# A change to a kernel

A Trainium2 kernel in raw Bass. Each change is traced through the code before it is run; then its result is given, and at the end why.

## The inputs

From the reference program:

~~~python
D_MODEL = 1024
BATCH = 1
SEQ = 512
DEPTH = 1
DEC_BATCH = 8
DEC_SEQ = 1
PAST_LEN = 4096
PAGE_SIZE = 128
MIX_WIDTH = D_MODEL
POOL_WIDTH = MIX_WIDTH // 2
POOL_GROUPS = 4
POOL_GROUP_DIM = POOL_WIDTH // POOL_GROUPS
POOL_WINDOWS = (2, 4, 8, 16)
POOL_BUF = max(POOL_WINDOWS) - 1
MLSTM_WIDTH = MIX_WIDTH - POOL_WIDTH
MLSTM_HEADS = 4
MLSTM_HEAD_DIM = MLSTM_WIDTH // MLSTM_HEADS
MLSTM_CHUNK = 64
N_MEM = 256
CA_HEADS = 4
CA_HEAD_DIM = D_MODEL // CA_HEADS
N_GROUPS = 4
EXPERTS_PER_GROUP = 4
N_EXPERTS = N_GROUPS * EXPERTS_PER_GROUP
TOP_K = 2
D_EXPERT = D_MODEL // 4
ALPHA = (2 * DEPTH) ** 0.25
BETA = (8 * DEPTH) ** -0.25
LN_EPS = 1e-5
GATE_OFF = POOL_WIDTH + 4 * MLSTM_WIDTH
IN_COLS = GATE_OFF + 2 * MLSTM_HEADS
kernel_name = "hymba_pool_mlstm_memxattn_hmoe_step"
F32 = jnp.float32
~~~

The reference program's inputs, by name, type and shape:

~~~text
x_prompt: float32 [1, 512, 1024]
x_sample: float32 [8, 1, 1024]
mem_prompt: float32 [1, 256, 1024]
cache_pool: float32 [1, 8, 15, 512]
state_mlstm_C: float32 [1, 8, 4, 128, 128]
state_mlstm_n: float32 [1, 8, 4, 128]
state_mlstm_m: float32 [1, 8, 4]
cache_mem_k: float32 [1, 8, 256, 4, 256]
cache_mem_v: float32 [1, 8, 256, 4, 256]
emb_ln_g: float32 [1024]
emb_ln_b: float32 [1024]
w_in: float32 [1, 1024, 2568]
b_i: float32 [1, 4]
b_f: float32 [1, 4]
pool_w: float32 [1, 4, 128, 128]
pool_scale: float32 [1, 512]
mlstm_norm_g: float32 [1, 512]
w_out: float32 [1, 1024, 1024]
ln1_g: float32 [1, 1024]
ln1_b: float32 [1, 1024]
ca_wq: float32 [1, 1024, 1024]
ca_wk: float32 [1, 1024, 1024]
ca_wv: float32 [1, 1024, 1024]
ca_wo: float32 [1, 1024, 1024]
ln2_g: float32 [1, 1024]
ln2_b: float32 [1, 1024]
w_gr: float32 [1, 1024, 4]
b_gr: float32 [1, 4]
w_er: float32 [1, 1024, 16]
b_er: float32 [1, 16]
w_gate: float32 [1, 16, 1024, 256]
w_up: float32 [1, 16, 1024, 256]
w_down: float32 [1, 16, 256, 1024]
ln3_g: float32 [1, 1024]
ln3_b: float32 [1, 1024]
~~~

## The kernel

This version passes the check below. Parts that the changes do not touch are left out, as marked.

~~~python
import numpy as np
import concourse.bass as bass
from concourse import mybir
from contextlib import ExitStack
F32 = mybir.dt.float32
BF16 = mybir.dt.bfloat16
U32 = mybir.dt.uint32
I32 = mybir.dt.int32
ALU = mybir.AluOpType
ACT = mybir.ActivationFunctionType
AX = mybir.AxisListType.X
D = 1024
NP_, NS = 512, 8
NTOK = NP_ + NS
NT = 5
TR = NTOK // NT
LAST = NP_ - (NT - 1) * TR
KC = D // 128
H, HD = 4, 128
PW = 512
NPOOL = 15
NM = 256
CE = 256
NE, NG, EG = 16, 4, 4
DE = 256
C = 128
# ... lines 27 to 33 stand in the diff
GRP = [(0, 3 * TR), (3 * TR, 2 * TR)]
COLS = 316
PADC = 16
BIG = -3.0e38
def rows_of(t):
    return LAST if t == NT - 1 else TR
# ... lines 40 to 49 left out
def layer_kernel(nc, a, o):
    (o_xp, o_xs, o_ppool, o_pC, o_pn, o_pm, o_pmk, o_pmv, o_spool, o_sC, o_sn, o_sm) = o
    ctx = ExitStack()
    with ctx:
        def sb(name, shape, dt=F32):
            return ctx.enter_context(nc.sbuf_tensor(name, shape, dt))
        def sem(name):
            return ctx.enter_context(nc.semaphore(name))
# ... lines 58 to 62 left out
        x2_d = dram("x2_d", [NTOK, D])
        lst_d = dram("lst_d", [NE * R, LW], U32)
        acc_d = dram("acc_d", [NTOK + R, D])
        lst_e = lst_d.rearrange("(r e) w -> r e w", e=NE)
        xn = sb("xn", [128, NT, D])
        xT = sb("xT", [128, KC, NTOK])
        wring = sb("wring", [128, WR, KC, 512])
        con = sb("con", [128, COLS])
        gb = sb("gb", [128, 2, D])
# ... lines 72 to 91 left out
        ps = [ctx.enter_context(nc.psum_tensor(f"ps{i}", [128, 512], F32)) for i in range(8)]
        RING_A, RING_D, MBANK = ps[0:3], ps[3:6], ps[6:8]
        ident = con[:, 0:128]
# ... lines 95 to 119 left out
        kw = gb[:, 0, 0:640].rearrange("p (t k) -> p t k", t=NT)
        Cout = gb[:, 1, 0:512].rearrange("p (b k) -> p b k", b=2)
        kvr = view(0, 6144, "p (s m d) -> p s m d", s=3, m=2)
# ... lines 123 to 129 stand in the diff
        xturn = view(9376, NT * D, "p (t k q) -> p t k q", t=NT, k=KC)
        xg = view(6304, 3072, "p (s d) -> p s d", s=3)
        xgT = view(9376, 3072, "p (s k c) -> p s k c", s=3, k=KC)
# ... lines 133 to 139 left out
        ctxs = smp[:, 2048:2304]
        Es = poolw[0:32, 0:2, :].rearrange("p a b -> p (a b)")
        sS = poolw[:, 2, 0:64].rearrange("p (m r) -> p m r", m=2)
# ... lines 143 to 146 left out
        mx4 = sb("mx4", [128, 12])
# ... lines 148 to 150 left out
        dst = sb("dst", [TR, 2, NT], U32)
        tokg = smp[0:TR, 1024:1024 + 2 * LW * NT].rearrange("p (t k w) -> p t k w", t=NT, k=2)
# ... lines 153 to 160 left out
        act_full, act_free, dve_full, dve_free = sem("act_full"), sem("act_free"), sem("dve_full"), sem("dve_free")
        dve_step, act_step, pool_step = sem("dve_step"), sem("act_step"), sem("pool_step")
        mem_in = [sem(f"mem_in{m}") for m in range(2)]
        wk_in = [sem(f"wk_in{q}") for q in range(3)]
        con_in, x_in, gb_in, small_in, cache_in = [sem(s) for s in ("con_in", "x_in", "gb_in", "small_in", "cache_in")]
        wgr_in, st_in, emb_in = sem("wgr_in"), sem("st_in"), sem("emb_in")
        blk_in = [sem(f"blk_in{i}") for i in range(WR)]
# ... lines 168 to 174 stand in the diff
        mb_full, wexp_done, sel_done = sem("mb_full"), sem("wexp_done"), sem("sel_done")
        c_out, un_out, sn_out = [sem(f"c_out{i}") for i in range(2)], sem("un_out"), sem("sn_out")
        sig_done = sem("sig_done")
# ... lines 178 to 183 left out
        hs_var, hs_rstd, hs_ready = sem("hs_var"), sem("hs_rstd"), sem("hs_ready")
        sq2_out, kq_done = sem("sq2_out"), sem("kq_done")
# ... lines 186 to 192 stand in the diff
        mask_ready, dst_ready, lst_zero, lst_out, idx_in = [sem(s) for s in ("mask_ready", "dst_ready", "lst_zero", "lst_out", "idx_in")]
        xg_in = [sem(f"xg_in{i}") for i in range(3)]
# ... lines 195 to 207 left out
        at, used = {}, {}
        def wcols(w, c0, n=512):
            return w[0].rearrange("(k p) c -> p k c", p=128)[:, :, c0:c0 + n]
        BLOCKS = [("wk0", wcols(a["ca_wk"], 0)), ("wk1", wcols(a["ca_wk"], 512)),
# ... lines 212 to 218 left out
        BI = {name: i for i, (name, _) in enumerate(BLOCKS)}
# ... lines 220 to 227 left out
        def add_windows(add, g, link):
            src = uT[:, g]
            for j in range(g + 1):
# ... lines 231 to 234 left out
                src = d
            return ins
        @block.tensor
        def _(pe):
            na, nd = [0], [0]
            def bank_a():
                k = na[0]
                na[0] += 1
                if k >= 3:
                    pe.wait_ge(act_free, k - 2)
                return RING_A[k % 3]
            def bank_d():
                k = nd[0]
                nd[0] += 1
                if k >= 3:
                    pe.wait_ge(dve_free, k - 2)
                return RING_D[k % 3]
# ... lines 252 to 270 left out
            for m in range(2):
                pe.wait_ge(mem_in[m], 16)
                for q in range(2):
# ... lines 274 to 276 left out
                    last.then_inc(act_full, 1)
            pe.wait_ge(act_free, 4)
            for name in ("wk0", "wk1", "wv0", "wv1"):
                w = wring[:, 0] if name == "wk0" else use_block(name)
                for m in range(2):
# ... lines 282 to 289 left out
                    last.then_inc(act_full, 1)
# ... lines 291 to 296 left out
            last.then_inc(dve_full, 1)
            pe.wait_ge(act_free, 8)
            for m in range(2):
                for q in range(2):
                    bk = bank_a()
                    for k in range(4):
                        last = nc.tensor.transpose(bk[:, k * 128:k * 128 + 128], mkn[:, m, (4 * q + k) * 128:(4 * q + k + 1) * 128], ident)
                    last.then_inc(act_full, 1)
            def transpose_x(t, ready):
                pe.wait_ge(ready, t + 1)
                for q in range(2):
                    bk = bank_a()
# ... lines 309 to 314 stand in the diff
            pe.wait_ge(wgr_in, 64)
            for c0, cn in GRP:
                bk = bank_a()
                contract(bk[0:36, 0:cn], lambda k: wg[:, k, :], lambda k: xT[:, k, c0:c0 + cn]).then_inc(act_full, 1)
            project("q", range(4))
            project("k", range(4))
            qk_groups = na[0]
            w = use_block("v")
            for t in range(NT):
                bk = bank_d()
                contract(bk[0:TR, :], lambda k: xT[:, k, t * TR:t * TR + TR], lambda k: w[:, k, :]).then_inc(dve_full, 1)
# ... lines 326 to 335 left out
            nc.tensor.transpose(bk[0:NS, 44:48], frow[:, NP_:NTOK], ident[0:4, 0:4]).then_inc(dve_full, 1)
            at["gcol"] = nd[0]
            pe.wait_ge(act_free, qk_groups)
            for src in (qT, kT):
# ... lines 340 to 342 left out
                last.then_inc(dve_full, 1)
# ... lines 344 to 347 left out
            last.then_inc(dve_full, 1)
# ... lines 349 to 351 left out
            def scores(h):
# ... lines 353 to 481 left out
            pe.wait_ge(act_free, na[0])
            project("wq0", range(4), groups=GRP[1:2])
            project("wq1", range(4), groups=GRP[1:2])
            pe.wait_ge(act_free, na[0])
            for q in range(2):
# ... lines 487 to 489 left out
                last.then_inc(act_full, 1)
            at["sample q"] = na[0]
            project("wq1", range(4), groups=GRP[0:1])
            pe.wait_ge(act_free, na[0])
            NQ = NT * 4
            def attend(n):
# ... lines 496 to 499 left out
                last.then_inc(act_full, 1)
                at["attend", n] = na[0]
            def transpose_probs(n):
                pe.wait_ge(prob_ready, n + 1)
# ... lines 504 to 506 left out
                last.then_inc(act_full, 1)
                at["probs", n] = na[0]
            def context(h, ec, group):
                c0, cn = group
                bk = bank_a()
                for m in range(2):
                    last = mm(bk[:, 0:cn], mv[:, m, h * CE + ec * 128:h * CE + ec * 128 + 128], paT[:, h, m, c0:c0 + cn], start=(m == 0), stop=(m == 1))
                last.then_inc(act_full, 1)
            for n in range(NQ):
                attend(n)
                if n >= 3:
                    transpose_probs(n - 3)
                if n >= 16:
# ... lines 520 to 542 stand in the diff
                for b in samples:
                    n = NS + b
                    pe.wait_ge(kv_in[n % 3], 16 * (n // 3 + 1))
                    for m in range(2):
                        for h in range(4):
                            last = mm(CTX[32 * h:32 * h + 32, 0:CE], paz[:, m, 4 * b + h, :], kvr[:, n % 3, m, h * CE:h * CE + CE],
                                      start=(b + m == 0), stop=(b == NS - 1 and m == 1))
# ... lines 550 to 560 stand in the diff
                at["router", t] = na[0]
            def router_rows(t):
                pe.wait_ge(act_free, at["router", t])
                bk = bank_d()
                nc.tensor.transpose(bk[0:TR, 0:20], lgT[:, t % 2, :], ident[0:20, 0:20]).then_inc(dve_full, 1)
                at["router rows", t] = nd[0]
            def count_choices(n):
                a0, a1 = ROUTED[n]
                pe.wait_ge(mask_ready, n + 1)
                bk = bank_d()
                for t in range(a0, a1 + (a1 == NT)):
                    for i in range(min(t + 1, NT)):
# ... lines 573 to 604 stand in the diff
            def turn_rows(e, s, k):
                if not (isinstance(e, int) and e == 0):
# ... lines 607 to 609 left out
                for q in range(2):
                    for j in range(4):
                        kk = 4 * q + j
                        last = nc.tensor.transpose(ps[q][:, j * C:j * C + C], xg[:, s, kk * 128:kk * 128 + 128], ident)
# ... lines 614 to 677 left out
        def _(sp):
            def block_load(i):
                if i >= WR:
                    sp.wait_ge(*used[i - WR])
                sp.dma_start(wring[:, i % WR], BLOCKS[i][1]).then_inc(blk_in[i % WR], 16)
            def kv_load(n):
                if n >= 3:
                    if n - 3 < NS:
                        sp.wait_ge(k_used, n - 2)
                    else:
                        sp.wait_ge(v_used, n - 3 - NS + 1)
                sp.dma_start(kvr[:, n % 3], kv_src[n].rearrange("(m p) h e -> p m (h e)", p=128)).then_inc(kv_in[n % 3], 16)
# ... lines 690 to 696 left out
            for q in range(4):
                sp.dma_start(wring[:, 0, 2 * q:2 * q + 2, :], BLOCKS[0][1][:, 2 * q:2 * q + 2, :]).then_inc(wk_in[q] if q < 3 else blk_in[0], 16)
            block_load(1)
            xp = a["x_prompt"][0]
            for t in range(NT):
                sp.dma_start(xn[0:rows_of(t), t, :], xp[t * TR:t * TR + rows_of(t), :]).then_inc(x_in, 16)
            sp.dma_start(xn[LAST:TR, NT - 1, :], a["x_sample"][:, 0, :]).then_inc(x_in, 16)
            sp.dma_start(gb[:, 0, :], a["emb_ln_g"].partition_broadcast(128)).then_inc(emb_in, 16)
            sp.dma_start(gb[:, 1, :], a["emb_ln_b"].partition_broadcast(128)).then_inc(emb_in, 16)
            block_load(2)
            sp.dma_start(cache, a["cache_pool"][0].rearrange("b r c -> (b r) c")).then_inc(cache_in, 16)
            for i in range(3, BI["wc0"] + 1):
                block_load(i)
# ... lines 710 to 716 stand in the diff
                    sp.wait_ge(kq_done, b - 3)
# ... lines 718 to 730 stand in the diff
                sp.wait_ge(*used[NB - WR + e])
                expert_load(e, e)
# ... lines 733 to 743 left out
            with sp.If(over > 0):
                sp.wait_ge(gu_full, NE)
                sp.wait_ge(lst_out, 16 * 2 * NT)
                sp.wait_ge(y_full, NE)
                with sp.Fori(0, NE) as e:
# ... lines 749 to 752 left out
                    for c in range(1, NCH):
# ... lines 754 to 757 left out
                        sp.dma_start(list1.bitcast(U32).unsqueeze(1), lst_e[c * C:c * C + C, bass.ds(e, 1), :]).then_inc(ov_idx, 16)
                sp.wait_ge(ov_go, NE * (NCH - 1) + 1)
            for s in range(3):
# ... lines 761 to 772 stand in the diff
            for i in range(2):
                sp.wait_ge(c_store[i], 16 * BUF.count(i))
            for i in range(2):
                sp.wait_ge(c_out[i], 64)
# ... lines 777 to 779 left out
            sp.wait_ge(sn_out, 16)
        @block.scalar
        def _(act):
            nf = [0]
            steps = [0]
            A = nc.scalar.activation
            def full():
                k = nf[0]
                nf[0] += 1
                act.wait_ge(act_full, k + 1)
                return RING_A[k % 3]
            def link(ins):
                steps[0] += 1
                ins.then_inc(act_step, 1)
                act.wait_ge(act_step, steps[0])
            act.dma_start(con[:, :], a["consts"]).then_inc(con_in, 16)
            for m in range(2):
                for q in range(2):
                    bk = full()
                    A(memT[:, 4 * q:4 * q + 4, m * 128:m * 128 + 128], bk[:, :].rearrange("p (k c) -> p k c", k=4), ACT.Copy).then_inc(act_free, 1)
            for name, dstn in (("k", mkn), ("v", mv)):
                for hf in range(2):
                    for m in range(2):
                        bk = full()
                        A(dstn[:, m, hf * 512:hf * 512 + 512], bk[:, :], ACT.Copy).then_inc(act_free, 1)
                        act.wait_ge(act_free, nf[0])
                        out = (o_pmk if name == "k" else o_pmv)[0, 0].rearrange("(m p) h e -> p m (h e)", p=128)
                        act.dma_start(out[:, m, hf * 512:hf * 512 + 512], dstn[:, m, hf * 512:hf * 512 + 512]).then_inc(mk_out if name == "k" else mv_out, 16)
            for m in range(2):
                for q in range(2):
                    bk = full()
                    A(mkT[:, 4 * q:4 * q + 4, m * 128:m * 128 + 128], bk[:, :].rearrange("p (k c) -> p k c", k=4), ACT.Copy).then_inc(act_free, 1)
            def take_x(t):
                for q in range(2):
                    bk = full()
                    A(xT[:, 4 * q:4 * q + 4, t * TR:t * TR + TR], bk[:, 0:4 * TR].rearrange("p (k c) -> p k c", k=4), ACT.Copy).then_inc(act_free, 1)
# ... lines 816 to 884 left out
            for g in range(4):
                for c0, cn in GRP:
                    bk = full()
                    A(mixT[:, g, c0:c0 + cn], bk[:, 0:cn], ACT.Copy, scale=colv[:, g:g + 1]).then_inc(act_free, 1)
# ... lines 889 to 897 left out
            for q in range(2):
                bk = full()
                A(qs2[:, q * 512:q * 512 + 512], bk[0:NS, :], ACT.Copy).then_inc(act_free, 1)
            take_queries(1, GRP[0:1])
            def take_context(h, ec, group, samples):
                c0, cn = group
                bk = full()
                cn -= samples
                A(ctxT[:, 2 * h + ec, c0:c0 + cn], bk[:, 0:cn], ACT.Copy).then_inc(act_free, 1)
            def take_probs(n):
# ... lines 908 to 932 stand in the diff
                    act.wait_ge(dve_full, at["router rows", t - 2])
                A(lgT[:, t % 2, :], bk[0:20, 0:TR], ACT.Identity, bias=colv[0:20, 10:11]).then_inc(act_free, 1)
            def route_exp(n):
                r = rt[:, ROUTED[n][0]:ROUTED[n][1], :]
# ... lines 937 to 951 stand in the diff
                A(xgT[:, s, 0:4, :], ps[0][:, :].rearrange("p (k c) -> p k c", k=4), ACT.Copy).then_inc(xgT_act, 1)
            def expert_exp(e, s):
# ... lines 954 to 956 left out
                A(sgm[:, 0, :], GU[s][:, 0:2 * C], ACT.Exp, scale=-1.0).then_inc(sgm_ready, 1)
            def expert_out(e, s, k):
# ... lines 959 to 962 left out
                A(ysb[:, s, 0:512], ps[4][:, :], ACT.Copy, scale=gate3[:, s:s + 1]).then_inc(y_act, 1)
# ... lines 964 to 966 left out
            for t in range(NT):
                A(xn[0:TR, t, :], xn[0:TR, t, :], ACT.Copy, scale=ALPHA).then_inc(xa_ready, 1)
                act.wait_ge(xa_ready, t + 1)
                act.dma_start(acc_d[t * TR:t * TR + TR, :], xn[0:TR, t, :]).then_inc(acc_out, 16)
# ... lines 971 to 1003 left out
        def _(dve):
            V = nc.vector
            nf = [0]
            steps = [0]
            def full():
                k = nf[0]
                nf[0] += 1
                dve.wait_ge(dve_full, k + 1)
                return RING_D[k % 3]
            def link(ins):
                steps[0] += 1
                ins.then_inc(dve_step, 1)
                dve.wait_ge(dve_step, steps[0])
# ... lines 1017 to 1056 left out
            for t in range(NT):
                bk = full()
                src = bk[0:TR, :].rearrange("p (h c) -> p h c", h=H)
# ... lines 1060 to 1203 left out
            head_norm2(3)
            carried(6)
            take_heads(3)
# ... lines 1207 to 1219 stand in the diff
                    dve.wait_ge(dve_free, nf[0])
                    if q == 0:
                        statistics(t, 0)
                norm(t, signal, first_known=True)
            dve.wait_ge(gb_in, 32)
            residual(0, x1_ready)
            carried(7)
            residual(1, x1_ready)
            bk = full()
            ck = P[0:NS, 10964:10964 + 512]
            link(V.tensor_tensor(v4(ck), v4(bk[0:NS, :]), b4(sg8[:, 16:20]), ALU.mult))
            V.tensor_tensor(vsn, vsn, ck, ALU.add).then_inc(dve_free, 1)
            dve.wait_ge(dve_free, nf[0])
# ... lines 1233 to 1245 left out
            residual(2, x1_ready)
            bk = full()
            for h in range(H):
                last = V.scalar_tensor_tensor(mixT[:, 4 + h, NP_:NTOK], bk[:, h * NS:h * NS + NS], colv[:, 4 + h:5 + h], sgT[:, h, NP_:NTOK], ALU.mult, ALU.mult)
            last.then_inc(dve_free, 1)
            residual(3, x1_ready)
            residual(4, x1_ready)
            NQ = NT * 4
# ... lines 1254 to 1267 stand in the diff
                V.tensor_reduce(mx4[0:TR, n % 4:n % 4 + 1], RING_A[k % 3][0:TR, 0:NM], AX, ALU.max, negate=True).then_inc(nmax_done, 1)
# ... lines 1269 to 1298 stand in the diff
                r, T = rt[:, a0:a1, :], a1 - a0
                one = {name: r[:, :, 88 + i:89 + i] for i, name in enumerate(("gmax", "m1", "m2", "acc", "pg", "xx"))}
                return r, T, one
            def choose(n):
                r, T, one = routing(n)
                gmax, m1, m2, acc = one["gmax"], one["m1"], one["m2"], one["acc"]
                g, e16, gx, og, o1, o2, ein = [r[:, :, lo:hi] for lo, hi in ((0, 4), (4, 20), (20, 24), (24, 28), (28, 32), (32, 36), (36, 40))]
                O1, O2, tmp = [r[:, :, lo:lo + 16].rearrange("p t (g j) -> p t g j", g=NG) for lo in (40, 56, 72)]
                sc4 = lambda x: x.broadcast_to([TR, T, 4])
                by_group = lambda x: x.unsqueeze(3).broadcast_to([TR, T, NG, EG])
                by_expert = lambda x: x.unsqueeze(2).broadcast_to([TR, T, NG, EG])
                rank = con[0:TR, 312:316].unsqueeze(1).broadcast_to([TR, T, 4])
                def first_of(x):
                    link(V.tensor_tensor(x, x, rank, ALU.mult))
                    link(V.tensor_reduce(acc, x, AX, ALU.max))
                    link(V.tensor_tensor(x, x, sc4(acc), ALU.is_equal))
                link(V.tensor_reduce(gmax, g, AX, ALU.max))
                V.tensor_tensor(gx, g, sc4(gmax), ALU.subtract).then_inc(rt_dve, 1)
                link(V.tensor_tensor(og, g, sc4(gmax), ALU.is_equal))
                first_of(og)
                link(V.tensor_tensor(tmp, e16.rearrange("p t (g j) -> p t g j", g=NG), by_group(og), ALU.mult))
                link(V.tensor_reduce(ein, tmp.rearrange("p t g j -> p t j g"), AX, ALU.add))
                link(V.tensor_reduce(m1, ein, AX, ALU.max))
                link(V.tensor_tensor(o1, ein, sc4(m1), ALU.is_equal))
                first_of(o1)
                link(V.scalar_tensor_tensor(ein, o1, BIG, ein, ALU.mult, ALU.add))
                link(V.tensor_reduce(m2, ein, AX, ALU.max))
                V.tensor_tensor(one["xx"], m2, m1, ALU.subtract).then_inc(rt_dve, 1)
                link(V.tensor_tensor(o2, ein, sc4(m2), ALU.is_equal))
                first_of(o2)
                V.tensor_tensor(O1, by_group(og), by_expert(o1), ALU.mult)
                link(V.tensor_tensor(O2, by_group(og), by_expert(o2), ALU.mult))
                a0, a1 = ROUTED[n]
                V.tensor_tensor(Mb16[:, a0:a1, :], r[:, :, 40:56], r[:, :, 56:72], ALU.add).then_inc(mask_ready, 1)
            def gates(n):
                r, T, one = routing(n)
                pg, xx = one["pg"], one["xx"]
                g1, g2 = [tokg[:, ROUTED[n][0]:ROUTED[n][1], k, 1:2] for k in range(2)]
                dve.wait_ge(rt_act, 2 * n + 2)
                link(V.tensor_reduce(pg, r[:, :, 20:24], AX, ALU.add))
                link(V.scalar_tensor_tensor(pg, xx, 1.0, pg, ALU.add, ALU.mult))
                link(V.reciprocal(g1, pg))
                link(V.tensor_tensor(g2, g1, xx, ALU.mult))
            def list_rows(n):
                a0, a1 = ROUTED[n]
                r, T, one = routing(n)
                bk = full()
                base = con[0:TR, 296:312].unsqueeze(1).broadcast_to([TR, T, NE])
                tmp = r[:, :, 72:88]
                last = V.scalar_tensor_tensor(tmp, bk[0:TR, a0 * NE:a1 * NE].rearrange("p (t e) -> p t e", t=T), float(NE), base, ALU.mult, ALU.add)
                if a1 == NT:
                    last = V.tensor_reduce(most[0:1, :], bk[0:1, NT * NE:(NT + 1) * NE], AX, ALU.max)
                last.then_inc(dve_free, 1)
                dve.wait_ge(dve_free, nf[0])
                both = r[:, :, 40:72].rearrange("p t (k e) -> p t k e", k=2)
                link(V.tensor_tensor(both, both, tmp.unsqueeze(2).broadcast_to([TR, T, 2, NE]), ALU.mult))
# ... lines 1355 to 1376 stand in the diff
            def expert_in(e, s):
                dve.wait_ge(xgT_full, e * 2 + 2)
                V.tensor_copy(xgT[:, s, 4:8, :], ps[1][:, :].rearrange("p (k c) -> p k c", k=4)).then_inc(xgT_dve, 1)
            def expert_hidden(e, s):
                dve.wait_ge(sgm_ready, e + 1)
                x = sgm[:, 0, :]
                V.tensor_scalar(x, x, 1.0, None, ALU.add).then_inc(hsteps, 1)
                dve.wait_ge(hsteps, e * 3 + 1)
                V.reciprocal(x, x).then_inc(hsteps, 1)
# ... lines 1386 to 1389 left out
            def expert_out(e, s, k):
# ... lines 1391 to 1394 left out
                V.tensor_scalar(ysb[:, s, 512:D], ps[5][:, :], gate3[:, s:s + 1], None, ALU.mult).then_inc(y_dve, 1)
# ... lines 1396 to 1450 left out
        def _(pool):
            G = nc.gpsimd
            steps = [0]
            def link(ins):
                steps[0] += 1
                ins.then_inc(pool_step, 1)
                pool.wait_ge(pool_step, steps[0])
# ... lines 1458 to 1472 left out
            def norm_rstd():
                x = rstd[0:TR, pows[0] % NT:pows[0] % NT + 1]
                pows[0] += 1
                pool.wait_ge(var_ready, pows[0])
                link(G.tensor_scalar(x, agg[0:TR, 1:2], LN_EPS, None, ALU.add))
                G.tensor_tensor(x, x, half[0:TR, 0:1], ALU.pow).then_inc(rstd_ready, 1)
# ... lines 1479 to 1569 left out
            def norm_vectors(gname, bname):
                pool.dma_start(gb[:, 0, :], a[gname][0].partition_broadcast(128)).then_inc(gb_in, 16)
                pool.dma_start(gb[:, 1, :], a[bname][0].partition_broadcast(128)).then_inc(gb_in, 16)
# ... lines 1573 to 1580 left out
            norm_rstd()
            update_state(7)
            norm_rstd()
            head_rstd(4, NS, H)
            for t in range(3):
# ... lines 1586 to 1591 stand in the diff
                pool.wait_ge(kv_in[b % 3], 16 * (b // 3 + 1))
                pool.wait_ge(qb_in[b % 4], 16 * (b // 4 + 1))
                x = kvr[:, b % 3]
                G.tensor_tensor(x, x, qb[:, b % 4:b % 4 + 1].broadcast_to([128, 2, D]), ALU.mult).then_inc(kq_done, 1)
# ... lines 1596 to 1616 stand in the diff
            pool.wait_ge(x2_out, 16 * NT)
            def gather(e):
# ... lines 1619 to 1621 left out
                pool.indirect_dma_start(out=xg[:, s, :], out_offset=None, in_=x2_d,
                                        in_offset=bass.IndirectOffsetOnAxis(ap=lists[:, e, 0:1].bitcast(U32), axis=0)).then_inc(xg_in[s], 16)
            def set_gate(e):
# ... lines 1625 to 1627 left out
                G.tensor_copy(gate3[:, e % 3:e % 3 + 1], lists[:, e, 1:2]).then_inc(gate_set, 1)
            def scatter(e):
# ... lines 1630 to 1635 left out
                pool.indirect_dma_start(out=acc_d, out_offset=bass.IndirectOffsetOnAxis(ap=lists[:, e, 2:3].bitcast(U32), axis=0),
                                        in_=ysb[:, e % 3, :], in_offset=None, compute_op=ALU.add).then_inc(y_out[e % 3], 16)
# ... lines 1638 to 1643 stand in the diff
                scatter_of = e - 5
                if scatter_of >= 0:
# ... lines 1646 to 1652 left out
            with pool.If(over > 0):
                pool.wait_ge(xgT_full, 2 * NE)
                pool.wait_ge(y_out[(NE - 1) % 3], 16 * ((NE - 1) // 3 + 1))
                def step(i, done):
                    G.tensor_tensor(turn[:, i:i + 1], turn[:, 3:4], turn[:, 3:4], ALU.mult).then_inc(done, 1)
                step(0, ov_turn)
                step(1, ov_back)
                step(2, ov_go)
                with pool.Fori(0, NE * (NCH - 1)) as n:
                    pool.wait_ge(ov_idx, n * 16 + 16)
                    step(0, ov_turn)
                    pool.indirect_dma_start(out=xg[:, 0, :], out_offset=None, in_=x2_d,
                                            in_offset=bass.IndirectOffsetOnAxis(ap=list1[:, 0:1].bitcast(U32), axis=0)).then_inc(ov_x, 16)
                    pool.wait_ge(ov_yc, n + 1)
                    step(1, ov_back)
                    pool.indirect_dma_start(out=acc_d, out_offset=bass.IndirectOffsetOnAxis(ap=list1[:, 2:3].bitcast(U32), axis=0),
# ... lines 1669 to 1678 stand in the diff
    import concourse.bacc as bacc
    from concourse.bass_utils import run_bass_kernel_spmd
# ... lines 1681 to 1686 left out
    outs = [nc.dram_tensor(f"out_{i}", shape, F32, kind="ExternalOutput").ap() for i, shape in enumerate(_OUTS)]
# ... lines 1688 to 1690 left out
~~~

## The check

Each version is built for the chip and then run in the instruction-level simulator with its race detector on. The run must end, and the outputs must be finite and agree with the reference within bounds. A version can fail by a data race, a semaphore race, a deadlock, NaN or inf, wrong values, a read of memory that it has not written, or a refusal by the build. The simulator fills memory that was never written with NaN and refuses most reads of bytes that still belong to an earlier tile.

## Change 1, to the kernel above

~~~diff
--- before.py
+++ after.py
@@ -27,7 +27,7 @@
 NCH = -(-NTOK // C)
 R = NCH * C
 WR = 3
-ROUTED = [(0, 3), (3, 4), (4, NT)]
+ROUTED = [(0, 2), (2, 3), (3, 4), (4, NT)]
 LW = 3
 ALPHA = 2.0 ** 0.25
 LN_EPS = 1e-5
@@ -123,7 +123,7 @@
         qcT = view(6304, 4160, "p (k c) -> p k c", k=KC)
         paT = view(10464, 4160, "p (h m c) -> p h m c", h=4, m=2)
         Er = view(14830, 1024, "p (s m) -> p s m", s=4)
-        qb = wring[:, 2].rearrange("p k c -> p (k c)").rearrange("p (s d) -> p s d", d=D)
+        qb = xT.rearrange("p k c -> p (k c)")[:, 0:4 * D].rearrange("p (s d) -> p s d", d=D)
         paz = view(14830, 2048, "p (m r c) -> p m r c", m=2, r=32)
         ctxT = mixT
         dnr = view(0, 6144, "p (s f d) -> p s f d", s=3, f=2)
@@ -168,7 +168,7 @@
         x0_ready, x1_ready, x2_ready, x3_ready = sem("x0_ready"), sem("x1_ready"), sem("x2_ready"), sem("x3_ready")
         x3_centred, x3_scaled, x4_ready, x_out = sem("x3_centred"), sem("x3_scaled"), sem("x4_ready"), sem("x_out")
         var_ready, rstd_ready = sem("var_ready"), sem("rstd_ready")
-        out_done = sem("out_done")
+        out_done, beta_out = sem("out_done"), sem("beta_out")
         mk_out, mv_out = sem("mk_out"), sem("mv_out")
         memset_done = sem("memset_done")
         rows_act, rows_dve = sem("rows_act"), sem("rows_dve")
@@ -186,7 +186,7 @@
         qb_in = [sem(f"qb_in{i}") for i in range(4)]
         kv_in = [sem(f"kv_in{i}") for i in range(3)]
         k_used, v_used = sem("k_used"), sem("v_used")
-        nmax_done, prob_ready = sem("nmax_done"), sem("prob_ready")
+        nmax_done, inv_done, prob_ready = sem("nmax_done"), sem("inv_done"), sem("prob_ready")
         s_nmax, s_exp, s_prob, paz_zero = sem("s_nmax"), sem("s_exp"), sem("s_prob"), sem("paz_zero")
         x2_out, x2_turned, ctx_copied = sem("x2_out"), sem("x2_turned"), sem("ctx_copied")
         rt_act, rt_dve = sem("rt_act"), sem("rt_dve")
@@ -309,6 +309,7 @@
                     for k in range(4):
                         last = nc.tensor.transpose(bk[:, k * TR:k * TR + TR], xn[0:TR, t, (4 * q + k) * 128:(4 * q + k + 1) * 128], ident[0:TR, 0:TR])
                     last.then_inc(act_full, 1)
+                at["x2 rows", t] = na[0]
             for t in range(NT):
                 transpose_x(t, x0_ready)
             pe.wait_ge(act_free, na[0])
@@ -520,23 +521,27 @@
                     pe.wait_ge(act_free, at["probs", 11])
                     for g in (2 * (n - 16), 2 * (n - 16) + 1):
                         context(g // 2, g % 2, GRP[0])
+            contexts_early = na[0]
             for n in range(NQ - 3, NQ):
                 transpose_probs(n)
-            pe.wait_ge(k_used, NS)
-            bk = bank_d()
-            for m in range(2):
-                last = nc.tensor.transpose(bk[0:32, m * 128:m * 128 + 128], sS[:, m, :], ident)
-            last.then_inc(dve_full, 1)
-            at["sample scores"] = nd[0]
             pe.wait_ge(act_free, at["probs", NQ - 1])
             for g in range(8):
                 context(g // 2, g % 2, GRP[1])
-            pe.wait_ge(s_prob, 1)
-            bk = bank_d()
-            for m in range(2):
-                last = nc.tensor.transpose(bk[:, m * 32:m * 32 + 32], Es[:, m * 128:m * 128 + 128], ident[0:32, 0:32])
-            last.then_inc(dve_full, 1)
-            at["sample probs"] = nd[0]
+            contexts_late = na[0]
+            def transpose_sample_scores():
+                pe.wait_ge(k_used, NS)
+                bk = bank_d()
+                for m in range(2):
+                    last = nc.tensor.transpose(bk[0:32, m * 128:m * 128 + 128], sS[:, m, :], ident)
+                last.then_inc(dve_full, 1)
+                at["sample scores"] = nd[0]
+            def transpose_sample_probs():
+                pe.wait_ge(s_prob, 1)
+                bk = bank_d()
+                for m in range(2):
+                    last = nc.tensor.transpose(bk[:, m * 32:m * 32 + 32], Es[:, m * 128:m * 128 + 128], ident[0:32, 0:32])
+                last.then_inc(dve_full, 1)
+                at["sample probs"] = nd[0]
             CTX = MBANK[0]
             def sample_context(samples):
                 pe.wait_ge(dve_free, at["sample probs"])
@@ -550,11 +555,11 @@
                     last.then_inc(v_used, 1)
             def transpose_context():
                 pe.wait_ge(ctx_copied, 1)
-                bk = bank_d()
+                bk = bank_a()
                 for ec in range(2):
                     last = nc.tensor.transpose(bk[:, ec * 256:ec * 256 + 128], ctxs[:, ec * 128:ec * 128 + 128], ident)
-                last.then_inc(dve_full, 1)
-                at["sample context"] = nd[0]
+                last.then_inc(act_full, 1)
+                at["sample context"] = na[0]
             def router(t):
                 bk = bank_a()
                 contract(bk[0:20, 0:TR], lambda k: wr[:, k, :], lambda k: xT[:, k, t * TR:t * TR + TR]).then_inc(act_full, 1)
@@ -573,32 +578,39 @@
                         last = mm(bk[0:TR, t * NE:t * NE + NE], (trib if i == t else onesb)[:, :], Mb16[:, i, :],
                                   start=(i == 0), stop=(i == min(t, NT - 1)))
                 last.then_inc(dve_full, 1)
-            pe.wait_ge(act_free, na[0])
+            pe.wait_ge(act_free, contexts_early)
             WC = ("wc0", "wc1")
             for t in range(NT):
+                if t == 2:
+                    pe.wait_ge(act_free, contexts_late)
                 if t == NT - 1:
-                    pe.wait_ge(dve_free, at["sample context"])
+                    pe.wait_ge(act_free, at["sample context"])
                 rows_project(t, WC[0:1], ctxT)
                 if t >= 2:
                     router_rows(t - 2)
+                if t == 1:
+                    transpose_sample_probs()
                 if t >= 1:
                     transpose_x(t - 1, x2_ready)
                 rows_project(t, WC[1:2], ctxT)
+                if t == 0:
+                    transpose_sample_scores()
+                if 1 <= t < NT - 1:
+                    sample_context(((0, 1, 2), (3, 4, 5), (6, 7))[t - 1])
                 if t >= 1:
-                    pe.wait_ge(act_free, na[0])
+                    pe.wait_ge(act_free, at["x2 rows", t - 1])
                     router(t - 1)
-                if t < 3:
-                    sample_context(((0, 1, 2), (3, 4, 5), (6, 7))[t])
-                if t == 2:
+                if t == NT - 2:
+                    count_choices(0)
                     transpose_context()
-            count_choices(0)
+            count_choices(1)
             router_rows(NT - 2)
             transpose_x(NT - 1, x2_ready)
             pe.wait_ge(act_free, na[0])
             router(NT - 1)
-            count_choices(1)
+            count_choices(2)
             router_rows(NT - 1)
-            count_choices(2)
+            count_choices(3)
             pe.wait_ge(dve_free, nd[0])
             GU = [ps[2], ps[3], ps[6]]
             YB = [ps[4], ps[5]]
@@ -710,7 +722,8 @@
             sp.wait_ge(act_full, at["pool"])
             for n in range(3):
                 kv_load(n)
-            sp.wait_ge(*used[BI["wq0"]])
+            block_load(BI["wc1"])
+            sp.wait_ge(*used[BI["wq1"]])
             sp.wait_ge(sq2_out, 16)
             for b in range(NS):
                 if b >= 4:
@@ -718,13 +731,13 @@
                 sp.dma_start(qb[:, b % 4], sq2_d[b].partition_broadcast(128)).then_inc(qb_in[b % 4], 16)
                 if b >= 2:
                     kv_load(b + 1)
-            sp.wait_ge(kq_done, NS)
-            block_load(BI["wc1"])
+            kv_load(NS + 1)
+            kv_load(NS + 2)
             sp.wait_ge(*used[NB - WR])
             expert_load(0, 0)
-            for n in range(NS + 1, 2 * NS):
+            for n in range(NS + 3, 2 * NS):
                 kv_load(n)
-            sp.wait_ge(dve_full, at["sample context"])
+            sp.wait_ge(v_used, NS)
             for e in range(3):
                 down_load(e, e)
             for e in (1, 2):
@@ -761,12 +774,8 @@
                 sp.wait_ge(y_out[s], 16 * (6 if s == 0 else 5))
             for t in range(NT):
                 sp.dma_start(xn[0:TR, t, :], acc_d[t * TR:t * TR + TR, :]).then_inc(x3_in[t], 16)
-            for t in range(NT):
-                if t < NT - 1:
-                    sp.wait_ge(x3_ready, t + 1)
-                else:
-                    sp.wait_ge(x4_ready, 1)
-                sp.dma_start(o_xp[0, t * TR:t * TR + rows_of(t), :], xn[0:rows_of(t), t, :]).then_inc(x_out, 16)
+            sp.wait_ge(x4_ready, 1)
+            sp.dma_start(o_xp[0, (NT - 1) * TR:NP_, :], xn[0:LAST, NT - 1, :]).then_inc(x_out, 16)
             sp.dma_start(o_xs.rearrange("b one d -> (b one) d"), xn[LAST:TR, NT - 1, :]).then_inc(x_out, 16)
             sp.wait_ge(x_out, 16 * (NT + 1))
             sp.wait_ge(out_done, 16 * 2)
@@ -908,25 +917,30 @@
                 t, h = divmod(n, 4)
                 bk = full()
                 A(paT[:, h, :, t * TR:t * TR + TR], bk[:, 0:2 * TR].rearrange("p (m c) -> p m c", m=2), ACT.Copy).then_inc(act_free, 1)
+            def scale_probs(n):
+                act.wait_ge(inv_done, n + 1)
+                s = n % 4
+                A(Er[0:TR, s, :], Er[0:TR, s, :], ACT.Copy, scale=mx4[0:TR, 8 + s:9 + s]).then_inc(prob_ready, 1)
             NQ = NT * 4
             act.wait_ge(c_store[1], 16 * BUF.count(1))
             for n in range(NQ):
                 bk = full()
                 act.wait_ge(nmax_done, n + 1)
                 A(Er[0:TR, n % 4, :], bk[0:TR, 0:NM], ACT.Exp, bias=mx4[0:TR, n % 4:n % 4 + 1], accum_out=mx4[0:TR, 4 + n % 4:5 + n % 4]).then_inc(act_free, 1)
+                if n >= 1:
+                    scale_probs(n - 1)
                 if n >= 3:
                     take_probs(n - 3)
                 if n >= 16:
                     for g in (2 * (n - 16), 2 * (n - 16) + 1):
                         take_context(g // 2, g % 2, GRP[0], 0)
+            scale_probs(NQ - 1)
             for n in range(NQ - 3, NQ):
                 take_probs(n)
-            for g in range(4):
+            for g in range(8):
                 take_context(g // 2, g % 2, GRP[1], NS)
             act.wait_ge(s_nmax, 1)
             A(Es, RING_D[(at["sample scores"] - 1) % 3][0:32, 0:NM], ACT.Exp, bias=mx4[0:32, 0:1], accum_out=mx4[0:32, 4:5]).then_inc(s_exp, 1)
-            for g in range(4, 8):
-                take_context(g // 2, g % 2, GRP[1], NS)
             def take_router(t):
                 bk = full()
                 if t >= 2:
@@ -937,15 +951,40 @@
                 for i, x in enumerate((r[:, :, 20:24], r[:, :, 93:94])):
                     act.wait_ge(rt_dve, 2 * n + i + 1)
                     A(x, x, ACT.Exp).then_inc(rt_act, 1)
-            for t in range(NT):
-                if t == NT - 1:
-                    route_exp(0)
-                take_x(t)
+            def take_sample_context():
+                bk = full()
+                assert nf[0] == at["sample context"]
+                for ec in range(2):
+                    src = bk[:, ec * 256:ec * 256 + 128].rearrange("p (h r) -> p h r", h=4)[:, :, 0:32:4]
+                    last = A(ctxT.rearrange("p (h e) c -> p h e c", e=2)[:, :, ec, NP_:NTOK], src, ACT.Copy)
+                last.then_inc(act_free, 1)
+            def turn_x(t):
                 act.wait_ge(x2_ready, t + 1)
                 A(xturn[0:TR, t], xn[0:TR, t, :].rearrange("p (q k) -> p k q", k=KC), ACT.Copy).then_inc(x2_turned, 1)
-                take_router(t)
-            route_exp(1)
+                act.wait_ge(x2_turned, t + 1)
+                act.dma_start(x2_d[t * TR:t * TR + TR, :], xturn[0:TR, t].rearrange("p k q -> p (k q)")).then_inc(x2_out, 16)
+            act.wait_ge(kq_done, NS)
+            for t in range(NT):
+                take_x(t)
+                if t < NT - 1:
+                    turn_x(t)
+                if t == NT - 3:
+                    act.wait_ge(v_used, NS)
+                    act.wait_ge(sn_out, 16)
+                    A(ctxs, MBANK[0][:, 0:CE], ACT.Copy).then_inc(ctx_copied, 1)
+                if t == NT - 2:
+                    take_router(t)
+                    route_exp(1)
+                elif t == NT - 1:
+                    take_router(t)
+                    turn_x(t)
+                else:
+                    take_router(t)
+                if t == NT - 3:
+                    take_sample_context()
+                    route_exp(0)
             route_exp(2)
+            route_exp(3)
             GU = [ps[2], ps[3], ps[6]]
             def expert_in(e, s):
                 act.wait_ge(xgT_full, e * 2 + 1)
@@ -1207,13 +1246,11 @@
             def take_logits(t):
                 bk = full()
                 V.tensor_copy(rt[:, t, 0:20], bk[0:TR, 0:20]).then_inc(dve_free, 1)
-            def residual(t, signal, logits=False):
+            def residual(t, signal, between=()):
                 for q in range(2):
-                    if q == 1 and logits:
-                        take_logits(t - 2)
-                        if t == NT - 1:
-                            dve.wait_ge(dve_free, nf[0])
-                            choose(0)
+                    if q == 1:
+                        for step in between:
+                            step()
                     bk = full()
                     x = xn[0:TR, t, q * 512:q * 512 + 512]
                     V.scalar_tensor_tensor(x, x, ALPHA, bk[0:TR, :], ALU.mult, ALU.add).then_inc(dve_free, 1)
@@ -1254,14 +1291,11 @@
             def finish_probs(n):
                 dve.wait_ge(act_free, at["attend", n])
                 s = n % 4
-                link(V.reciprocal(mx4[0:TR, 8 + s:9 + s], mx4[0:TR, 4 + s:5 + s]))
-                V.tensor_scalar(Er[0:TR, s, :], Er[0:TR, s, :], mx4[0:TR, 8 + s:9 + s], None, ALU.mult).then_inc(prob_ready, 1)
+                V.reciprocal(mx4[0:TR, 8 + s:9 + s], mx4[0:TR, 4 + s:5 + s]).then_inc(inv_done, 1)
             def sample_scores(b):
                 dve.wait_ge(kq_done, b + 1)
                 V.tensor_reduce(sS[:, :, 4 * b:4 * b + 4], kvr[:, b % 3].rearrange("p m (h e) -> p m h e", h=4), AX, ALU.add).then_inc(k_used, 1)
-            sample_scores(0)
-            sample_scores(1)
-            later = (2, 5, 8, 11, 14, 17)
+            later = (8, 10, 12, 14, 16, 18)
             for n in range(NQ):
                 k = at["attend", n] - 1
                 dve.wait_ge(act_full, k + 1)
@@ -1269,30 +1303,24 @@
                 if n >= 1:
                     finish_probs(n - 1)
                 if n in later:
-                    sample_scores(2 + later.index(n))
+                    sample_scores(later.index(n))
             finish_probs(NQ - 1)
-            bk = full()
-            assert nf[0] == at["sample scores"]
-            V.tensor_reduce(mx4[0:32, 0:1], bk[0:32, 0:NM], AX, ALU.max, negate=True).then_inc(s_nmax, 1)
-            dve.wait_ge(s_exp, 1)
-            V.reciprocal(mx4[0:32, 8:9], mx4[0:32, 4:5]).then_inc(dve_free, 1)
-            dve.wait_ge(dve_free, nf[0])
-            V.tensor_scalar(Es, Es, mx4[0:32, 8:9], None, ALU.mult).then_inc(s_prob, 1)
-            bk = full()
-            dve.wait_ge(paz_zero, 1)
-            for m in range(2):
-                diag = paz[:, m].rearrange("p r c -> p (r c)")[:, 0:32 * 32:33]
-                last = V.tensor_copy(diag, bk[:, m * 32:m * 32 + 32])
-            last.then_inc(dve_free, 1)
-            def take_sample_context():
-                dve.wait_ge(v_used, NS)
-                dve.wait_ge(sn_out, 16)
-                V.tensor_copy(ctxs, MBANK[0][:, 0:CE]).then_inc(ctx_copied, 1)
+            sample_scores(NS - 2)
+            sample_scores(NS - 1)
+            def sample_softmax():
                 bk = full()
-                assert nf[0] == at["sample context"]
-                for ec in range(2):
-                    src = bk[:, ec * 256:ec * 256 + 132].rearrange("p (h r) -> p h r", h=4)[:, :, 0:32:4]
-                    last = V.tensor_copy(ctxT.rearrange("p (h e) c -> p h e c", e=2)[:, :, ec, NP_:NTOK], src)
+                assert nf[0] == at["sample scores"]
+                V.tensor_reduce(mx4[0:32, 0:1], bk[0:32, 0:NM], AX, ALU.max, negate=True).then_inc(s_nmax, 1)
+                dve.wait_ge(s_exp, 1)
+                V.reciprocal(mx4[0:32, 8:9], mx4[0:32, 4:5]).then_inc(dve_free, 1)
+                dve.wait_ge(dve_free, nf[0])
+                V.tensor_scalar(Es, Es, mx4[0:32, 8:9], None, ALU.mult).then_inc(s_prob, 1)
+            def take_sample_probs():
+                bk = full()
+                dve.wait_ge(paz_zero, 1)
+                for m in range(2):
+                    diag = paz[:, m].rearrange("p r c -> p (r c)")[:, 0:32 * 32:33]
+                    last = V.tensor_copy(diag, bk[:, m * 32:m * 32 + 32])
                 last.then_inc(dve_free, 1)
             def routing(n):
                 a0, a1 = ROUTED[n]
@@ -1355,22 +1383,27 @@
                 link(V.tensor_reduce(r[:, :, 89:91], both, AX, ALU.add))
                 V.tensor_copy(dst[:, :, a0:a1], r[:, :, 89:91].rearrange("p t k -> p k t")).then_inc(dst_ready, 1)
             dve.wait_ge(gb_in, 64)
-            for t in range(NT):
-                if t == 3:
-                    take_sample_context()
-                residual(t, x2_ready, logits=t >= 2)
+            def choose_now(n):
+                dve.wait_ge(dve_free, nf[0])
+                choose(n)
+            residual(0, x2_ready)
+            sample_softmax()
+            residual(1, x2_ready, between=(take_sample_probs,))
+            residual(2, x2_ready, between=(lambda: take_logits(0),))
+            residual(3, x2_ready, between=(lambda: take_logits(1), lambda: choose_now(0)))
             gates(0)
             list_rows(0)
-            take_logits(NT - 2)
-            dve.wait_ge(dve_free, nf[0])
-            choose(1)
+            residual(4, x2_ready, between=(lambda: take_logits(2), lambda: choose_now(1)))
             gates(1)
             list_rows(1)
-            take_logits(NT - 1)
-            dve.wait_ge(dve_free, nf[0])
-            choose(2)
+            take_logits(NT - 2)
+            choose_now(2)
             gates(2)
             list_rows(2)
+            take_logits(NT - 1)
+            choose_now(3)
+            gates(3)
+            list_rows(3)
             link(V.tensor_scalar(most[:, :], most[:, :], float(C), None, ALU.is_gt))
             V.tensor_copy(flag[0:1, 0:1], most[:, :]).then_inc(flag_ready, 1)
             GU = [ps[2], ps[3], ps[6]]
@@ -1586,6 +1619,7 @@
                 norm_rstd()
             pool.wait_ge(x1_ready, NT)
             norm_vectors("ln2_g", "ln2_b")
+            pool.dma_start(o_xp[0, 0:(NT - 1) * TR, :], a["ln3_b"][0].partition_broadcast((NT - 1) * TR)).then_inc(beta_out, 16)
             pool.wait_ge(act_free, at["sample q"])
             pool.dma_start(sq2_d, qs2).then_inc(sq2_out, 16)
             for b in range(NS):
@@ -1596,21 +1630,21 @@
             pool.wait_ge(sq2_out, 16)
             pool.wait_ge(act_free, at["probs", 4 * NT - 1])
             G.memset(paz, 0.0).then_inc(paz_zero, 1)
-            for t in range(NT):
-                norm_rstd()
-                pool.wait_ge(x2_turned, t + 1)
-                pool.dma_start(x2_d[t * TR:t * TR + TR, :], xturn[0:TR, t].rearrange("p k q -> p (k q)")).then_inc(x2_out, 16)
-            norm_vectors("ln3_g", "ln3_b")
             for w in (0, 2):
                 G.iota(tokg[:, :, :, w].bitcast(I32), pattern=[[TR, NT], [0, 2]], base=0, channel_multiplier=1).then_inc(tok_ready, 1)
             pool.wait_ge(tok_ready, 2)
-            for t in range(NT):
-                for n, (a0, a1) in enumerate(ROUTED):
-                    if t == a0:
-                        pool.wait_ge(dst_ready, n + 1)
-                for k in range(2):
-                    pool.indirect_dma_start(out=lst_d, out_offset=bass.IndirectOffsetOnAxis(ap=dst[:, k, t:t + 1], axis=0),
-                                            in_=tokg[:, t, k, :].bitcast(U32), in_offset=None).then_inc(lst_out, 16)
+            def scatter_lists(n):
+                pool.wait_ge(dst_ready, n + 1)
+                for t in range(*ROUTED[n]):
+                    for k in range(2):
+                        pool.indirect_dma_start(out=lst_d, out_offset=bass.IndirectOffsetOnAxis(ap=dst[:, k, t:t + 1], axis=0),
+                                                in_=tokg[:, t, k, :].bitcast(U32), in_offset=None).then_inc(lst_out, 16)
+            for t in range(NT - 1):
+                norm_rstd()
+            scatter_lists(0)
+            norm_rstd()
+            for n in range(1, len(ROUTED)):
+                scatter_lists(n)
             pool.wait_ge(lst_out, 16 * 2 * NT)
             pool.dma_start(lists.bitcast(U32), lst_e[0:C, :, :]).then_inc(idx_in, 16)
             pool.wait_ge(idx_in, 16)
@@ -1638,6 +1672,7 @@
             for e in range(3):
                 gather(e)
                 set_gate(e)
+            norm_vectors("ln3_g", "ln3_b")
             for e in range(3, NE + 2):
                 if e < NE:
                     gather(e)
@@ -1669,10 +1704,10 @@
                                             in_=ysb[:, 0, :], in_offset=None, compute_op=ALU.add).then_inc(ov_out, 16)
                     pool.wait_ge(ov_out, n * 16 + 16)
                     step(2, ov_go)
+            pool.wait_ge(beta_out, 16)
             for t in range(NT - 1):
                 pool.wait_ge(x3_scaled, t + 1)
-                x = xn[0:TR, t, :]
-                G.tensor_tensor(x, x, gb[0:TR, 1, :], ALU.add).then_inc(x3_ready, 1)
+                pool.dma_start(o_xp[0, t * TR:t * TR + TR, :], xn[0:TR, t, :], accum_op=ALU.add).then_inc(x_out, 16)
 _OUTS = [(1, 512, 1024), (8, 1, 1024), (1, 1, 15, 512), (1, 1, 4, 128, 128), (1, 1, 4, 128), (1, 1, 4),
          (1, 1, 256, 4, 256), (1, 1, 256, 4, 256), (1, 8, 15, 512), (1, 8, 4, 128, 128), (1, 8, 4, 128), (1, 8, 4)]
 def kernel(**inputs):
~~~

### Trace

1. The diff, in order.
 - ROUTED: three groups become four.
 - `qb` moves from `wring` slot 2 into `xT`.
 - New semaphores `beta_out`, `inv_done`.
 - PE: sample transposes become functions; the sample-context transpose moves from RING_D to RING_A; the projection loop is reordered.
 - SP: `wc1` loads earlier, kv loads 9 and 10 come earlier, `down_load` waits `v_used`, fewer final stores.
 - ACT: scales probabilities, copies `ctxs`, takes the sample context with a new slice, turns x and stores `x2_d`.
 - DVE: `later` changes, softmax pieces move between residuals.
 - Pool: beta preload, iota earlier, list scatters split, accumulating DMA stores.

2. RING_D order. PE produces: rows 0 (wc0, wc1), sample scores; rows 1 wc0, sample probs, rows 1 wc1; rows 2 wc0, logits 0, rows 2 wc1; rows 3 wc0, logits 1, rows 3 wc1, counts 0; rows 4 wc0, logits 2, rows 4 wc1; counts 1, logits 3, counts 2, logits 4, counts 3. DVE consumes: `residual(0)`, `sample_softmax()`, `residual(1, ... take_sample_probs)`, `residual(2 ... take_logits(0))`, `residual(3 ... take_logits(1), choose_now(0))`, `list_rows(0)`, `residual(4 ... take_logits(2), choose_now(1))`, and then the tail. The sequences agree item by item.

3. RING_A order. PE: x 0, router 0, x 1, router 1, x 2, router 2, context transpose, x 3, router 3, x 4, router 4. ACT at t = 2 = NT-3: `take_x(2)`, `turn_x(2)`, the `ctxs` copy (not a ring bank), `take_router(2)`, `take_sample_context()`, `route_exp(0)`. The order matches, and the assert on `at["sample context"]` agrees.

4. Is there a cycle at t = 3? PE's `count_choices(0)` needs `mask_ready` 1, from `choose(0)` inside `residual(3)`, which waits nothing from ACT's exponentials. `transpose_context` needs `ctx_copied`, whose ACT wait `v_used, NS` is met by `sample_context((6, 7))`, issued earlier on PE. `gates(0)` waits `rt_act` 2, which ACT reaches after the context transpose, and PE needs nothing from `gates(0)` before that. Pool does four `norm_rstd`, then waits `dst_ready` 1, given by `list_rows(0)` before `residual(4)` needs the fifth. No cycle.

5. `qb` in `xT`: 4*1024 = 4096 of 8*520 = 4160 columns, so it fits. SP waits `used[BI["wq1"]]` before the first qb load, after PE's last printed projection from `xT`. ACT's next writes follow `act.wait_ge(kq_done, NS)`, so Pool's reads are finished. The setting of `used` is left out; no printed line contradicts that reading.

6. kv ring: `kv_load(9)` needs `k_used` 7 and `kv_load(10)` needs 8. DVE runs scores 0 to 5 at n = 8, 10, ..., 18 and 6, 7 after the loop, with no wait on those loads. `kv_load(11)` needs `v_used` 1, given at t = 1. `down_load` over `kvr` waits `v_used` 8, PE's last value read. Closed.

7. Probability scaling. For n = 0, ACT's exponential gives `act_free`, DVE's reciprocal gives `inv_done` 1, and `scale_probs(0)` runs at iteration 1. Could the reciprocal for n = 4 overwrite `mx4[8]` while scaling 0 still reads it? It waits for exponential 4, which follows `take_probs(0)`, which needs PE's transpose, which waits `prob_ready` 1. Closed; the same chain protects slot 0 of `Er`.

8. Early projection. `contexts_early` covers eight GRP[0] contexts, columns 0 to 311, tiles 0 to 2. t = 2 waits `contexts_late`, and t = 4 waits the sample context. Columns suffice.

9. The sample context slice. What rows does CTX hold? Scores sit at index 4b+h (`sS[:, :, 4 * b:4 * b + 4]`). The diagonal copy uses `[:, 0:32 * 32:33]` on r = 32, c = 32, so `paz[:, m, r, c]` is nonzero only where r = c. The matmul writes `CTX[32 * h:32 * h + 32]` with stationary `paz[:, m, 4 * b + h, :]`. As a matmul computes lhsT.T @ rhs (the Trainium skill, TensorE page), its only nonzero output row is 32h + 4b + h = 33h + 4b. For h = 1, b = 0 that is row 33; for h = 3, b = 7, row 127.

10. After the transpose these rows are columns of `bk`. The removed line took `ec * 256 + 132` split with h=4: 33 columns per head, picking 33h + 4b. The added line is `bk[:, ec * 256:ec * 256 + 128].rearrange("p (h r) -> p h r", h=4)[:, :, 0:32:4]`: 32 per head, picking 32h + 4b. For h = 0 both pick 4b. For h = 1, b = 0 it picks column 32, row 32 of CTX: index c = 0 in head 1's block. Head 1 contributes only at c = 4b+1, so the element is a sum of zeros times values. For h = 2 and 3 the same: c = 4b never equals 4b'+h with h in 1 to 3. Could the ctxs copy or the transpose shift rows? `ctxs` is a straight copy of `MBANK[0][:, 0:CE]` and the transpose uses `ident`; neither shifts. So heads 1, 2 and 3 of all eight sample tokens receive exact zero context, finite and initialised.

11. Does it reach an output? `ctxT[..., NP_:NTOK]` feeds the last row tile's projection, the residual, routing and `o_xs`. Three quarters of the cross-attention contribution disappears for every sample token, and its routing may change as well.

12. The output stores: Pool's four and SP's two give 96 on `x_out`, the awaited `16 * (NT + 1)`. The accumulate is issued from Pool, which the Trainium skill's DMA page requires, and `beta_out` orders the preload first. The iota's earlier place in `smp` depends on left-out lines.

13. Weighing: ring orders, waits and reuse traced here close. The 32-column stride in `take_sample_context` is certain on every schedule and yields zeros, not NaN, and no race. The forecast is wrong values in the sample outputs.

Verdict before the run: it gives wrong values (chance of passing: 4 in 100).

### Result

The version failed with a semaphore race.

~~~text
SemaphoreRace: SP (I-2817) increments semaphore 130:x_out from 64 to 80 and is not ordered after Pool (I-5483)'s wait for it >= 64, which can be met by Pool (I-5462) (incremented it to 16), Pool (I-5464) (incremented it to 32), Pool (I-5466) (incremented it to 48), Pool (I-5468) (incremented it to 64) and also by Pool (I-5464) (incremented it to 32), Pool (I-5466) (incremented it to 48), Pool (I-5468) (incremented it to 64) and this update: on hardware the wait may pass after either.
~~~

## Trying a fix

Semaphore 130, `x_out`, takes four increments of 16 from Pool's accumulating stores and two from SP's stores. I-5483 is Pool's wait for at least 64; no printed Pool line waits on `x_out`, so it is likely a closing wait over Pool's own DMAs. SP's I-2817 follows only `x4_ready`, neither that wait nor all four Pool stores, so three Pool stores plus one SP store also make 64. Moving Pool's stores onto SP's semaphore set this off; step 12 checked only the total, 96. Each engine's stores need separate counting. `beta_out` can count SP's pair without another semaphore, provided SP first waits for the preload's 16. Separately, step 10's 32-column stride misses rows 33h + 4b; the 132-column slice must return.

~~~diff
--- before.py
+++ after.py
@@ -776,7 +776,9 @@
                 sp.dma_start(xn[0:TR, t, :], acc_d[t * TR:t * TR + TR, :]).then_inc(x3_in[t], 16)
             sp.wait_ge(x4_ready, 1)
-            sp.dma_start(o_xp[0, (NT - 1) * TR:NP_, :], xn[0:LAST, NT - 1, :]).then_inc(x_out, 16)
-            sp.dma_start(o_xs.rearrange("b one d -> (b one) d"), xn[LAST:TR, NT - 1, :]).then_inc(x_out, 16)
-            sp.wait_ge(x_out, 16 * (NT + 1))
+            sp.wait_ge(beta_out, 16)
+            sp.dma_start(o_xp[0, (NT - 1) * TR:NP_, :], xn[0:LAST, NT - 1, :]).then_inc(beta_out, 16)
+            sp.dma_start(o_xs.rearrange("b one d -> (b one) d"), xn[LAST:TR, NT - 1, :]).then_inc(beta_out, 16)
+            sp.wait_ge(beta_out, 16 * 3)
+            sp.wait_ge(x_out, 16 * (NT - 1))
             sp.wait_ge(out_done, 16 * 2)
             for i in range(2):
@@ -956,5 +958,5 @@
                 assert nf[0] == at["sample context"]
                 for ec in range(2):
-                    src = bk[:, ec * 256:ec * 256 + 128].rearrange("p (h r) -> p h r", h=4)[:, :, 0:32:4]
+                    src = bk[:, ec * 256:ec * 256 + 132].rearrange("p (h r) -> p h r", h=4)[:, :, 0:32:4]
                     last = A(ctxT.rearrange("p (h e) c -> p h e c", e=2)[:, :, ec, NP_:NTOK], src, ACT.Copy)
                 last.then_inc(act_free, 1)
~~~

Only Pool's four stores now raise `x_out`, so 64 means all four. SP's increments of `beta_out` follow the preload counted by Pool's wait for 16; SP then awaits 48 there and 64 on `x_out`. No semaphore is added. The restored slice reads at most column 127 of each transposed half. Remaining risks are a left-out use of these semaphores and a later fault hidden by the race; the printed orders make passing likely. Chance of passing: 80 in 100.

The patched version stopped with an error in the simulator.

~~~text
RuntimeError: Attempt to update semaphore #134 beta_out but it's being used by a software dma
~~~

### A second try, on top of the first

The run shows that the first patch fell short: its cause still stands, but its choice of semaphore was wrong, and no race was reported before the stop. Semaphore 134, `beta_out`, is raised by Pool's preload, a DMA whose descriptors are made in software. The first patch let SP's two hardware-generated stores raise it too, and the simulator refuses such an update even when a wait orders it. Thus semaphores must be divided by issuing engine, with no sharing. Two suffice: `beta_out` for Pool's preload and four accumulating stores, 16 + 64 = 80, and `x_out` for SP's two stores, 32. Pool already waits for 16 before its stores, so that wait counts only the preload; SP awaits both totals. The restored 132-column slice stays.

~~~diff
--- before.py
+++ after.py
@@ -776,9 +776,8 @@
                 sp.dma_start(xn[0:TR, t, :], acc_d[t * TR:t * TR + TR, :]).then_inc(x3_in[t], 16)
             sp.wait_ge(x4_ready, 1)
-            sp.wait_ge(beta_out, 16)
-            sp.dma_start(o_xp[0, (NT - 1) * TR:NP_, :], xn[0:LAST, NT - 1, :]).then_inc(beta_out, 16)
-            sp.dma_start(o_xs.rearrange("b one d -> (b one) d"), xn[LAST:TR, NT - 1, :]).then_inc(beta_out, 16)
-            sp.wait_ge(beta_out, 16 * 3)
-            sp.wait_ge(x_out, 16 * (NT - 1))
+            sp.dma_start(o_xp[0, (NT - 1) * TR:NP_, :], xn[0:LAST, NT - 1, :]).then_inc(x_out, 16)
+            sp.dma_start(o_xs.rearrange("b one d -> (b one) d"), xn[LAST:TR, NT - 1, :]).then_inc(x_out, 16)
+            sp.wait_ge(x_out, 16 * 2)
+            sp.wait_ge(beta_out, 16 * NT)
             sp.wait_ge(out_done, 16 * 2)
             for i in range(2):
@@ -1710,5 +1709,5 @@
             for t in range(NT - 1):
                 pool.wait_ge(x3_scaled, t + 1)
-                pool.dma_start(o_xp[0, t * TR:t * TR + TR, :], xn[0:TR, t, :], accum_op=ALU.add).then_inc(x_out, 16)
+                pool.dma_start(o_xp[0, t * TR:t * TR + TR, :], xn[0:TR, t, :], accum_op=ALU.add).then_inc(beta_out, 16)
 _OUTS = [(1, 512, 1024), (8, 1, 1024), (1, 1, 15, 512), (1, 1, 4, 128, 128), (1, 1, 4, 128), (1, 1, 4),
          (1, 1, 256, 4, 256), (1, 1, 256, 4, 256), (1, 8, 15, 512), (1, 8, 4, 128, 128), (1, 8, 4, 128), (1, 8, 4)]
~~~

Each semaphore now has one issuing engine on every printed line, so no hardware-generated store updates one that a software DMA uses. Pool's stores follow its wait for 16, hence cannot meet it early; SP's waits of 32 and 80 are the complete totals. No semaphore is added. A left-out use of either semaphore, or another fault beyond this stop, remains possible, but the printed counts close. Chance of passing: 86 in 100.

The patched version passed the check.

The run confirms the split by issuing engine: `beta_out` to 80 for Pool, `x_out` to 32 for SP. It cures the race and adds no wait before any printed store; by the same rules a fresh semaphore for Pool's stores should also do. "with no sharing" is too wide: the message concerns only a semaphore used by a software DMA. The slice was not tested alone, the closing wait stays likely, and the patched version was not run on a chip.

## Why change 1 failed

Where a `>=` wait counts DMA increments, an increment that it did not count is safe only if it is ordered after that wait, or after the increments the wait counted. The rule comes from the simulator; the Trainium skill's DMA page gives the same arithmetic for DMAs sharing a semaphore. Before the change, every printed `x_out` increment was SP's.

The first try's run adds a second rule: the simulator refuses another engine's DMA update of a semaphore that a software DMA uses, even where a wait for that DMA's count comes first.

Chip harm is unclear: the failing version's `sp.wait_ge(x_out, 16 * (NT + 1))` needs every store's full count, so SP still held until every store landed. What follows Pool's wait is not printed.

The trace in hindsight. Step 12 stopped short. Its sum is right, but it tests only SP's wait for the full total; it considered no smaller wait on `x_out` and never asked whether the two queues' increments are ordered. The diff showed the change of ownership: afterwards `.then_inc(x_out, 16)` stands on both queues.

Steps 9 to 11 named another fault, the 128-column slice in ACT's `take_sample_context`. Their arithmetic holds: the data lie at 33h + 4b, and the failing line picks 32h + 4b. It was not what stopped the run, and its effect on the outputs was not run alone. The patched version restores `ec * 256 + 132`.

Step 13 went wrong when it said that the waits traced here close, for it rested on step 12's sum; it forecast wrong values from the slice alone, where the run stopped on a semaphore race.

To carry over. When a change leaves one semaphore with increments from more than one queue, check the total, and check for every wait below it that each increment the wait does not count is ordered after the wait or after the increments it counts; and do not let another engine's DMA update a semaphore that a software DMA uses, even behind a wait.
